# A change to a kernel

A Trainium2 kernel in raw Bass. Each change is traced through the code before it is run; then its result is given, and at the end why.

## The inputs

From the reference program:

~~~python
D_MODEL = 1024
BATCH = 1
SEQ = 256
DEPTH = 2
DEC_BATCH = 8
DEC_SEQ = 8
PAST_LEN = 2048
PAGE_SIZE = 128
N_EVEN = (DEPTH + 1) // 2
N_ODD = DEPTH // 2
NORM_EPS = 1e-6
MLA_HEADS = 8
MLA_NOPE = 64
MLA_ROPE = 32
MLA_V = 64
MLA_Q_RANK = 384
MLA_KV_RANK = 256
MLA_LAT = MLA_KV_RANK + MLA_ROPE
MLA_SCALE = (MLA_NOPE + MLA_ROPE) ** -0.5
ROPE_THETA = 10000.0
Q_BLOCK = 128
RWKV_HEADS = 8
RWKV_HEAD = 64
RWKV_DIM = RWKV_HEADS * RWKV_HEAD
RWKV_W_LORA = 64
RWKV_A_LORA = 64
RWKV_G_LORA = 128
RWKV_PROJ = 3 * RWKV_DIM + RWKV_W_LORA + RWKV_A_LORA + RWKV_G_LORA
RWKV_SPLITS = [RWKV_DIM, 2 * RWKV_DIM, 3 * RWKV_DIM, 3 * RWKV_DIM + RWKV_W_LORA, 3 * RWKV_DIM + RWKV_W_LORA + RWKV_A_LORA]
RWKV_LN_EPS = 64e-5
EVEN_IN = MLA_Q_RANK + MLA_LAT + RWKV_PROJ
EVEN_MIX = MLA_HEADS * MLA_V + RWKV_DIM
GLA_HEADS = 4
GLA_DK = 128
GLA_DV = 256
GLA_KDIM = GLA_HEADS * GLA_DK
GLA_VDIM = GLA_HEADS * GLA_DV
GLA_GATE_RANK = 16
GLA_GATE_NORM = 16.0
GLA_CHUNK = 64
D_FF = 2816
~~~

The reference program's inputs, by name, type and shape:

~~~text
x_prompt: float32 [1, 256, 1024]
x_sample: float32 [8, 8, 1024]
cache_mla: float32 [1, 160, 128, 288]
state_rwkv: float32 [1, 8, 8, 64, 64]
state_rwkv_shift: float32 [1, 8, 1792]
state_gla: float32 [1, 8, 4, 128, 256]
page_table: int32 [8, 16]
norm_mix_even: float32 [1, 1024]
norm_ffn_even: float32 [1, 1024]
w_in_even: float32 [1, 1024, 2464]
mla_q_norm: float32 [1, 384]
mla_kv_norm: float32 [1, 256]
mla_w_uq: float32 [1, 384, 768]
mla_w_uk: float32 [1, 256, 8, 64]
mla_w_uv: float32 [1, 256, 8, 64]
rwkv_mu: float32 [1, 1792]
rwkv_w0: float32 [1, 512]
rwkv_w2: float32 [1, 64, 512]
rwkv_a0: float32 [1, 512]
rwkv_a2: float32 [1, 64, 512]
rwkv_g2: float32 [1, 128, 512]
rwkv_k_k: float32 [1, 8, 64]
rwkv_k_a: float32 [1, 8, 64]
rwkv_r_k: float32 [1, 8, 64]
rwkv_ln_g: float32 [1, 8, 64]
rwkv_ln_b: float32 [1, 8, 64]
w_out_even: float32 [1, 1024, 1024]
ffn_w_gu_even: float32 [1, 1024, 5632]
ffn_w_down_even: float32 [1, 2816, 1024]
norm_mix_odd: float32 [1, 1024]
norm_ffn_odd: float32 [1, 1024]
w_in_odd: float32 [1, 1024, 3088]
gla_a2: float32 [1, 16, 512]
gla_ab: float32 [1, 512]
gla_norm: float32 [1, 4, 256]
w_out_odd: float32 [1, 1024, 1024]
moe_router: float32 [1, 1024, 8]
moe_w_gu: float32 [1, 8, 1024, 7168]
moe_w_down: float32 [1, 8, 3584, 1024]
final_norm: float32 [1024]
~~~

## The kernel

This version passes the check below. Parts that the changes do not touch are left out, as marked.

~~~python
from contextlib import ExitStack
import numpy as np
import concourse.bass as bass
from concourse import mybir
F32 = mybir.dt.float32
F32R = mybir.dt.float32r
I32 = mybir.dt.int32
ALU = mybir.AluOpType
ACT = mybir.ActivationFunctionType
AX_X = mybir.AxisListType.X
P = 128
D = 1024
DC = D // P
SEQ, NB, DS = 256, 8, 8
TOK = SEQ + NB * DS
TILES = [(0, P), (P, P), (2 * P, NB * DS)]
PAST, PAGE = 2048, 128
NPAGE = PAST // PAGE
H = 8
NOPE, ROPE, VD = 64, 32, 64
# ... lines 21 to 32 left out
DFF, DFE = 2816, 3584
# ... lines 34 to 49 left out
def constants():
# ... lines 51 to 54 left out
    f["ones"] = np.ones((P, P))
# ... lines 56 to 93 left out
    f["before"] = (i < j)
# ... lines 95 to 111 left out
def done(eng, ins, sig):
    ins.then_inc(sig.sem, 1)
# ... lines 114 to 116 left out
def model(nc, A, O):
# ... lines 118 to 129 left out
    def sbuf(scope, name, shape, dt=F32):
        names[0] += 1
        return scope.enter_context(nc.sbuf_tensor(f"{name}_{names[0]}", shape, dt))
    with ctx:
        CC, _ = constants()
        consts = sbuf(ctx, "consts", [P, sum(n for _, n in CC.values())])
        def C(name, rows=P, lo=0, hi=None):
            at, n = CC[name]
            return consts[0:rows, at + lo:at + (n if hi is None else hi)]
        vecs = sbuf(ctx, "vecs", [P, NVEC])
        def V(name, k=0, n=1):
            return vecs[:, VEC[name][0] + k:VEC[name][0] + k + n]
        xT = sbuf(ctx, "xT", [P, DC, TOK])
# ... lines 143 to 160 stand in the diff
            jobs = sbuf(mo, "jobs", [1, MAXJOB], I32)
# ... lines 162 to 168 stand in the diff
        for n in (3 * NE + 3, 192, 192, 3 * NE, 3 * NE, 3 * 8, NE, 24, 24, 24, 24, 8, 4):
            r_.append(hrow[:, at:at + n])
            at += n
        assert at <= 768
        r_l9, r_rank, r_mask, r_top = (r_[n].rearrange("p (i e) -> p i e", i=3) for n in (0, 3, 4, 5))
# ... lines 174 to 181 left out
        ps = [ctx.enter_context(nc.psum_tensor(f"bank{b}", [P, 512], F32)) for b in range(8)]
        dve_order, act_order, pool_order, stored = (Signal(ctx.enter_context(nc.semaphore(x))) for x in (
            "dve_order", "act_order", "pool_order", "stored"))
        def dv(v, ins):
            done(v, ins, dve_order)
        def ac(s, ins):
            done(s, ins, act_order)
        def po(g, ins):
            done(g, ins, pool_order)
        def store(eng, dst, src):
            eng.dma_start(dst, src).then_inc(stored.sem, 16)
            stored.n += 16
        def load(eng, dst, src, sig):
            eng.dma_start(dst, src).then_inc(sig.sem, 16)
            sig.n += 16
        class Linear:
            def __init__(self, name, tiles, banks):
                self.full, self.act, self.dve = sem(name + "_full"), sem(name + "_act"), sem(name + "_dve")
                self.tiles, self.banks = tiles, banks
                assert len(banks) % 2 == 0
# ... lines 202 to 223 left out
        def rms_steps(name, src, chunks, gain, dst, width, eps=EPS, bank=7, scratch=None):
            sq_ready, sum_ready, var_ready, rstd_ready = (sem(f"{name}_{x}") for x in ("sq", "sum", "var", "rstd"))
            def dve(v):
                dv(v, v.tensor_tensor(scratch[:, 0:chunks, :], src, src, ALU.mult))
# ... lines 228 to 232 left out
                for k in range(chunks):
                    last = v.scalar_tensor_tensor(out=dst[:, k, :], in0=src[:, k, :], scalar=gain[:, k:k + 1],
                                                  in1=rstd[:, :], op0=ALU.mult, op1=ALU.mult)
                dv(v, last)
            def pe(t):
                t.wait_ge(sq_ready, 1)
                for k in range(chunks):
                    mm = t.matmul(ps[bank][:, 0:TOK], C("ones"), scratch[:, k, :], start=(k == 0), stop=(k == chunks - 1))
# ... lines 241 to 249 left out
        def projection(name, w_dram, pieces, outs, src, norm=None):
            NS, NSP, NBK = 4, 3, 8
            with ExitStack() as st:
# ... lines 253 to 260 left out
                before = [sum(o[4] == outs[n][4] for o in outs[:n]) for n in range(len(outs))]
                def view(buf, slot, i):
                    n = pieces[i][1]
                    return buf[:, slot, 0:DC * n].rearrange("p (c n) -> p c n", c=DC)
# ... lines 265 to 272 left out
                with nc.Block() as block:
# ... lines 274 to 292 left out
                    def _(v):
                        if norm:
                            norm[0](v)
                        for i in range(len(pieces)):
                            if i < 2:
                                part = slice(DC // 2 * i, DC // 2 * (i + 1))
                                dv(v, v.tensor_copy(xhi[:, part, :], src[:, part, :]))
                                v.tensor_tensor(xlo[:, part, :], src[:, part, :], xhi[:, part, :].bitcast(F32), ALU.subtract).then_inc(x_split, 1)
# ... lines 301 to 305 left out
                    def _(t):
                        if norm:
                            norm[1](t)
                        for n, (piece, at, width, tile, _, _) in enumerate(outs):
                            if n == 0 or outs[n - 1][0] != piece:
                                t.wait_ge(split, piece + 1)
                            if n >= NBK:
                                t.wait_ge(taken[outs[n - NBK][4]], before[n - NBK] + 1)
# ... lines 314 to 325 left out
        with ExitStack() as ev:
# ... lines 327 to 330 left out
            with ExitStack() as ml:
# ... lines 332 to 341 left out
                with ExitStack() as st:
                    NS, NSP, NBK = 4, 3, 6
                    flat_h, flat_m = (x[:, :, :].rearrange("p c t -> p (c t)") for x in (hT, mixT))
                    xtok = [flat_h[:, 0:D], flat_h[:, D:2 * D], flat_m[:, 0:D]]
# ... lines 346 to 355 left out
                    ident_in, x_in = sem("ident_in"), [sem(f"x_in{i}") for i in range(3)]
# ... lines 357 to 366 left out
                    def piece_view(buf, slot, i):
                        n = pieces[i][1]
                        return buf[:, slot, 0:DC * n].rearrange("p (c n) -> p c n", c=DC)
                    with nc.Block() as block:
                        @block.sync
                        def _(sp):
                            w = A["w_in_even"][0].rearrange("(c p) n -> p c n", p=P)
                            def load_piece(i):
                                at, n = pieces[i]
                                if i >= NS:
                                    sp.wait_ge(split, i - NS + 1)
                                sp.dma_start(piece_view(ring, i % NS, i), w[:, :, at:at + n]).then_inc(landed[i % NS], 16)
                            sp.dma_start(consts[:, 0:257], A["consts"][:, 0:257]).then_inc(ident_in, 16)
                            for t in range(2):
                                sp.dma_start(xtok[t], A["x_prompt"][0, t * P:(t + 1) * P, :]).then_inc(x_in[t], 16)
                            sp.dma_start(xtok[2][0:64, :], A["x_sample"].rearrange("b t d -> (b t) d")).then_inc(x_in[2], 16)
                            for i in range(2):
                                load_piece(i)
                            load(sp, consts[:, 257:], A["consts"][:, 257:], consts_in)
                            for i in range(2, len(pieces)):
                                load_piece(i)
# ... lines 388 to 398 left out
                        def _(t):
                            t.wait_ge(ident_in, 16)
                            for g in range(6):
                                i, half = g // 2, g % 2
                                if half == 0:
                                    t.wait_ge(x_in[i], 16)
# ... lines 405 to 413 left out
                            for n, (piece, at, width, _) in enumerate(outs):
# ... lines 415 to 417 left out
                                if fresh and piece == SUM2_AT:
                                    t.wait_ge(sq2_ready, 1)
                                    for k in range(3):
                                        t.matmul(ps[6][:, 0:TOK], C("ones"), sq[:, k, :], start=(k == 0), stop=(k == 2))
                                    t.wait_ge(rt_ready, 1)
                                    for k in range(2):
                                        mm = t.matmul(ps[7][:, 0:TOK], C("ones"), sq[:, 3 + k, :], start=(k == 0), stop=(k == 1))
# ... lines 425 to 439 left out
                        def _(s):
# ... lines 441 to 466 left out
                            for i in range(1, len(pieces)):
                                split_hi(i)
                                if i == 1:
                                    s.wait_ge(sum_full, 1)
                                    s.activation(rstd[:, :], ps[7][:, 0:TOK], ACT.Sqrt, bias=C("eps"), scale=1.0 / D).then_inc(rt_ready, 1)
# ... lines 472 to 476 left out
                        def _(v):
# ... lines 478 to 494 left out
                            def take(piece):
                                for n, (p_, _, width, dst) in enumerate(outs):
                                    if p_ == piece:
                                        v.wait_ge(full, n + 1)
                                        ins = v.tensor_tensor(dst, ps[n % NBK][0:width, 0:TOK], rstd[0:width, :], ALU.mult)
                                        ins.then_inc(taken, 1)
# ... lines 501 to 566 left out
                with ExitStack() as qs:
                    qlT = sbuf(qs, "qlT", [P, 2, H, TOK])
                    qpT = sbuf(qs, "qpT", [P, 2, TOK])
                    with ExitStack() as st:
# ... lines 571 to 590 left out
                        with nc.Block() as block:
# ... lines 592 to 761 left out
                            def _(v):
# ... lines 763 to 781 left out
                                src = ps[7][0:2 * ROPE, :].rearrange("p (h b t) -> p b h t", h=H, b=NB)
                                v.tensor_copy(qsp[0:ROPE, 0:NB:2, :].rearrange("p b (h t) -> p b h t", h=H), src[0:ROPE, 0:NB:2])
                                v.tensor_copy(qodd.rearrange("p b (h t) -> p b h t", h=H), src[0:ROPE, 1:NB:2])
                                v.tensor_copy(qsp[ROPE:2 * ROPE, 1:NB:2, :].rearrange("p b (h t) -> p b h t", h=H), src[ROPE:2 * ROPE, 1:NB:2]).then_inc(q_turned, 1)
# ... lines 786 to 1007 left out
            with ExitStack() as rk:
# ... lines 1009 to 1018 left out
                with ExitStack() as st:
# ... lines 1020 to 1036 left out
                    with nc.Block() as block:
# ... lines 1038 to 1143 left out
                        def _(t):
# ... lines 1145 to 1175 left out
                            for n in range(9):
# ... lines 1177 to 1179 left out
                                src = (bF, kF, rwT)[n // 3]
# ... lines 1181 to 1192 left out
                with ExitStack() as st:
# ... lines 1194 to 1198 left out
                    with nc.Block() as block:
                        @block.tensor
                        def _(t):
                            n = xn = tn = dn = 0
                            for i, (lo, r) in enumerate(TILES):
# ... lines 1204 to 1220 left out
                                for li, s_ in enumerate(LEVELS[i]):
                                    lastlev = li == len(LEVELS[i]) - 1
                                    for g in range(2):
                                        t.wait_ge(x_ready, xn - 1 + g)
                                        if li:
                                            t.wait_ge(d_ready, dn - 1 + g)
# ... lines 1227 to 1241 left out
                        def _(v):
                            n = xn = tn = dn = 0
                            for i, (lo, r) in enumerate(TILES):
# ... lines 1245 to 1267 left out
                                for li, s_ in enumerate(LEVELS[i]):
# ... lines 1269 to 1275 left out
                                    for g in range(2):
                                        dn += 1
                                        v.wait_ge(d_full, dn)
# ... lines 1279 to 1284 left out
                with ExitStack() as st:
                    NCH = SEQ // RC
                    YB = (4, 7)
                    ST = sbuf(st, "ST", [P, NCH + 1, 4, RD])
# ... lines 1289 to 1295 left out
                    SN = S0T
# ... lines 1297 to 1305 left out
                    with nc.Block() as block:
                        @block.tensor
                        def _(t):
# ... lines 1309 to 1382 left out
                            for n in range(1 + NB):
                                if n >= 2:
                                    t.wait_ge(o_ready, n - 1)
                                for pr in range(4):
                                    src = ST[:, NCH, pr, :] if n == 0 else SN[:, n - 1, pr, :]
# ... lines 1388 to 1464 left out
        with ExitStack() as od:
            FC, GU, KG, HALF = DFF // P, DFF // 256, DC // 2, 2048
# ... lines 1467 to 1496 left out
            with ExitStack() as st:
# ... lines 1498 to 1502 left out
                dn = [(half, k, min(4, FC - k)) for half in range(2) for k in range(0, FC, 4)]
# ... lines 1504 to 1522 left out
                (hi_ready, split, full, used, dn_full, odd_act, odd_dve, x_added, x_hi, x_split, sq_ready, sum_full, root_ready,
                 m_hi, m_split, mean_full, ysq_ready, var_full, yroot_ready, yr_ready, yr_full, yr_taken, mix_ready,
                 gate_ready, gu_free, sil_ready, prod_ready, hhi_ready, hid_ready) = (sem(x) for x in (
# ... lines 1526 to 1549 left out
                with nc.Block() as block:
# ... lines 1551 to 1580 left out
                    def _(t):
# ... lines 1582 to 1609 left out
                        for i in range(GU0, DN0):
# ... lines 1611 to 1625 left out
                            mm.then_inc(used, 1)
                            if i == GU0:
                                t.wait_ge(sq_ready, 1)
                                t.matmul(ps[7][:, 0:TOK], C("ones"), sq[:, 0, :], start=True, stop=True).then_inc(sum_full, 1)
                        for i in range(DN0, ODD0):
                            half, k0, n = dn[i - DN0]
                            t.wait_ge(split, i + 1)
                            if half == 0:
                                t.wait_ge(gu_free, 2 * (GU - 1))
                                t.wait_ge(hid_ready, k0 + n)
# ... lines 1636 to 1643 left out
                            if k0 + n < FC:
                                mm.then_inc(used, 1)
                        for n, (piece, at, width, tile, _) in enumerate(outs):
# ... lines 1647 to 1690 left out
                            if n == 1:
                                t.wait_ge(sq_ready, 2)
                                t.matmul(ps[0][:, 0:TOK], C("ones"), sq[:, 0, :], start=True, stop=True).then_inc(sum_full, 1)
# ... lines 1694 to 1703 left out
                    def _(s):
# ... lines 1705 to 1709 left out
                        def x_part(k, gain, base):
                            s.wait_ge(x_added, base + k + 1)
# ... lines 1712 to 1727 left out
                        for i in range(3, PIECES):
# ... lines 1729 to 1737 left out
                            if i == 6:
                                s.wait_ge(sum_full, 1)
                                s.activation(rstd[:, :], ps[7][:, 0:TOK], ACT.Sqrt, bias=C("eps"), scale=1.0 / D).then_inc(root_ready, 1)
                            g = (i - 8) // 2
                            if i >= 8 and i % 2 == 0 and g < GU:
                                for j in range(2):
                                    s.wait_ge(gate_ready, 2 * g + j + 1)
                                    s.activation(hT[:, 4 + j, :], hT[:, j, :], ACT.Silu).then_inc(sil_ready, 1)
# ... lines 1746 to 1751 left out
                            if i == ODD0 + 2:
                                s.wait_ge(sum_full, 2)
                                s.activation(rstd[:, :], ps[0][:, 0:TOK], ACT.Sqrt, bias=C("eps"), scale=1.0 / D).then_inc(root_ready, 1)
                            if i == ODD0 + 4:
                                s.wait_ge(ab_ready, 1)
                                ac(s, s.activation(t2, t2, ACT.Exp, scale=-1.0))
                                ac(s, s.activation(t2, t2, ACT.Ln, bias=C("ones")[:, 0:1]))
# ... lines 1759 to 1770 left out
                        for k in range(0, DC, 2):
                            s.wait_ge(*taken(len(outs) - DC + k + 1))
                            ins = s.activation(gS[:, k:k + 2, :], gS[:, k:k + 2, :], ACT.Silu)
                            if k < 6:
                                ac(s, ins)
# ... lines 1776 to 1778 left out
                    def _(v):
# ... lines 1780 to 1783 left out
                        def x_add(m, bank, base):
                            v.tensor_tensor(xT[:, m, :], xT[:, m, :], ps[bank][:, 0:TOK], ALU.add).then_inc(x_added, 1)
                        def x_part(k, gain, base):
                            v.wait_ge(x_hi, base + k + 1)
# ... lines 1788 to 1832 left out
                        for i in range(3, PIECES):
# ... lines 1834 to 1845 left out
                            if gated:
                                b = 4 * (g % 2)
                                v.wait_ge(used, 2 * (g + 1))
# ... lines 1849 to 1872 left out
                            if gated:
                                v.wait_ge(gu_free, 2 * (g + 1))
                                for j in range(2):
                                    v.wait_ge(sil_ready, 2 * g + j + 1)
                                    v.tensor_tensor(hT[:, 6 + j, :], hT[:, 4 + j, :], hT[:, 2 + j, :], ALU.mult).then_inc(prod_ready, 1)
                                for j in range(2):
                                    n = 2 * g + j
                                    v.wait_ge(hhi_ready, n + 1)
                                    v.tensor_tensor(hlo[:, n, :], hT[:, 6 + j, :], hhi[:, n, :].bitcast(F32), ALU.subtract).then_inc(hid_ready, 1)
# ... lines 1882 to 1938 left out
            m_landed = [sem(f"moe_landed{n}") for n in range(NSM)]
            used, jobs_ready = sem("pieces_used"), sem("jobs_ready")
            (f_added, f_sq, f_acc, f_gained, f_sums, f_root, f_rms, f_rows, f_act, f_dve) = (
# ... lines 1942 to 1944 left out
            FORDER = [0, 2, 4, 6, 1, 3, 5, 7]
            flat_ring = m_ring[:, :, :].rearrange("p s n -> p (s n)")
            f_x, f_s = (flat_ring[:, n * DC * TOK:(n + 1) * DC * TOK].rearrange("p (c t) -> p c t", c=DC) for n in range(2))
            f_sum, f_tmp = (flat_ring[:, 2 * DC * TOK + n * TOK:2 * DC * TOK + (n + 1) * TOK] for n in range(2))
            f_r = f_tmp[:, 0:3]
# ... lines 1950 to 1975 stand in the diff
                NS, NSP = 4, 3
                ring2 = sbuf(st, "out_ring", [P, NS, DC * P])
                whi = sbuf(st, "out_w_hi", [P, NSP, DC * P], F32R)
                wlo = sbuf(st, "out_w_lo", [P, NSP, DC * P], F32R)
# ... lines 1980 to 2014 left out
                with nc.Block() as block:
                    @block.sync
                    def _(sp):
# ... lines 2018 to 2025 left out
                        for m in range(4):
                            sp.wait_ge(us_taken, 2 * m + 2)
                            for b in (m, 4 + m):
                                store(sp, O["new_gla_sample"][0, b].rearrange("h k v -> k h v"), Ss[:, b, :, :])
# ... lines 2030 to 2045 stand in the diff
                        rest = sp.value_load(njobs[0:1, 0:1], min_val=1, max_val=7)
                        with sp.Fori(0, rest) as j:
                            load_job(sp.value_load(jobs[0:1, bass.ds(j + STATIC, 1)], min_val=0, max_val=NE - 1), j, STATIC, 0)
                        for i, (lo, r) in enumerate(TILES):
# ... lines 2050 to 2055 left out
                    def _(t):
# ... lines 2057 to 2130 left out
                        for i, (lo, r) in enumerate(TILES):
                            mm = t.matmul(ps[LB[i]][0:r, NE:NE + 1], acc[:, lo:lo + r], C("ones")[:, 0:1], start=True, stop=True)
# ... lines 2133 to 2135 left out
                        def gather(s_, bank):
                            for i, (lo, r) in enumerate(TILES):
                                for y in range(4):
                                    mm = t.matmul(ps[bank][SL * y:SL * y + SL, 0:256], m_sel[0:r, i, SL * s_:SL * s_ + SL], row[0:r, i, 256 * y:256 * (y + 1)],
                                                  start=(i == 0), stop=(i == 2), tile_position=(0, SL * y))
# ... lines 2141 to 2149 left out
                        for i, (lo, r) in enumerate(TILES):
                            for k in range(i + 1):
                                rk_ = TILES[k][1]
                                lhs = C("before", r, 0, r) if k == i else C("ones", rk_, 0, r)
                                t.matmul(ps[1][0:r, i * NE:(i + 1) * NE], lhs, r_mask[0:rk_, k, :], start=(k == 0), stop=(k == i))
                        for k in range(3):
                            rk_ = TILES[k][1]
                            mm = t.matmul(ps[1][:, 3 * NE:4 * NE], C("ones", rk_), r_mask[0:rk_, k, :], start=(k == 0), stop=(k == 2))
# ... lines 2158 to 2160 left out
                        t.sem_inc(used, NSM)
# ... lines 2162 to 2164 left out
                        for s_ in range(SG):
                            gather(s_, 3 + s_)
                        SB, DB = [6, 7, 3, 4], [6, 7, 2]
                        def scatter(z, banks=SB):
                            for s_ in range(SG):
                                for y in range(4):
                                    part = slice(SL * y, SL * y + SL)
                                    mm = t.matmul(ps[banks[y]][:, 0:TOK], Y[part, s_, z * P:(z + 1) * P], selT[part, s_, :], start=(s_ == 0), stop=(s_ == SG - 1), tile_position=(SL * y, 0))
                            mm.then_inc(yo_full, 1)
                        def job(j, base):
                            def count(per, c):
                                return per * j + (per * base + c)
                            again = not (isinstance(j, int) and j == 0)
                            looped = not isinstance(j, int)
                            x_in = m_x[:, 1 if looped else j % 2]
                            def first(a, g, k, s_):
                                if a == 0 and g == 0 and k == 0:
                                    t.wait_ge(x_ready, count(SG, s_ + 1))
                                    if s_ == 0 and again:
                                        t.wait_ge(st_ready, count(SG, 0))
                                    if s_ == 2 and again:
                                        t.wait_ge(y_ready, count(SG, -2))
                            def products(act, banks, k, s_, slot, at, w, start, stop, before=None):
                                for g3 in range(SG):
                                    if before:
                                        before(g3)
                                    for y in range(4):
# ... lines 2192 to 2208 stand in the diff
                                        t.wait_ge(y_ready, count(SG, 0))
# ... lines 2210 to 2217 stand in the diff
                                        t.wait_ge(st_ready, count(SG, 1))
# ... lines 2219 to 2226 stand in the diff
                                        t.wait_ge(st_ready, count(SG, 2 + s_))
# ... lines 2228 to 2249 stand in the diff
                            job(j, 0)
                        t.wait_ge(jobs_ready, 1)
                        rest = t.value_load(njobs[0:1, 0:1], min_val=1, max_val=7)
                        with t.Fori(0, rest) as j:
                            job(j, STATIC)
                        t.wait_ge(y_ready, t.snap(SG * rest + SG * STATIC))
                        t.wait_ge(st_ready, t.snap(SG * rest + SG * STATIC))
                        t.wait_ge(x_ready, t.snap(SG * rest + SG * (STATIC + 1)))
                        for z in range(2):
                            scatter(z, FSB[z])
                        for n, c in enumerate((0, 2, 1, 3, 4, 6, 5, 7)):
                            t.wait_ge(f_gained, FORDER.index(c) + 1)
                            if n == 0:
                                t.wait_ge(f_added, 4)
                            if n == 4:
                                t.wait_ge(f_added, DC)
                            for i, (lo, r) in enumerate(TILES):
# ... lines 2267 to 2276 stand in the diff
                            if i >= NSP:
                                s.wait_ge(full, i - NSP + 1)
                            s.wait_ge(landed[i % NS], 16 * (i // NS + 1))
                            s.activation(whi[:, i % NSP, :], ring2[:, i % NS, :], ACT.Copy).then_inc(hi_ready, 1)
                        def mix_hi(n):
# ... lines 2282 to 2324 left out
                        s.activation(r_rms, r_l9[:, :, NE], ACT.Sqrt, bias=C("eps"), scale=1.0 / D).then_inc(rt_ready, 1)
# ... lines 2326 to 2331 left out
                        for i, (lo, r) in enumerate(TILES):
                            s.activation(gate[0:r, i, 0:NE], gate[0:r, i, 0:NE], ACT.Exp, scale=r_rms[0:r, i:i + 1])
                            ins = s.activation(r_top[0:r, i, 1:2], r_top[0:r, i, 1:2], ACT.Exp, scale=r_rms[0:r, i:i + 1])
                        ins.then_inc(ex_out, 1)
                        def silu_job(j, base):
                            def count(per, c):
                                return per * j + (per * base + c)
# ... lines 2339 to 2358 stand in the diff
                        for j in range(STATIC):
                            silu_job(j, 0)
                        s.wait_ge(jobs_ready, 1)
                        rest = s.value_load(njobs[0:1, 0:1], min_val=1, max_val=7)
                        with s.Fori(0, rest) as j:
                            silu_job(j, STATIC)
# ... lines 2365 to 2369 left out
                        s.wait_ge(f_sums, 1)
                        for i, (lo, r) in enumerate(TILES):
                            last = s.activation(f_r[0:r, i:i + 1], ps[5][0:r, i:i + 1], ACT.Sqrt, bias=C("eps", r), scale=1.0 / D)
# ... lines 2373 to 2378 left out
                    def _(v):
# ... lines 2380 to 2461 left out
                        def row_out(n):
                            v.wait_ge(rh_full, n + 1)
                            i, r = n // 2, TILES[n // 2][1]
                            v.tensor_scalar(row[0:r, i, 512:D], ps[RB[n]][0:r, :], r_rms[0:r, i:i + 1], None, ALU.mult).then_inc(rh_dve, 1)
# ... lines 2466 to 2477 left out
                        for s_ in range(SG):
# ... lines 2479 to 2482 left out
                        dv(v, v.tensor_tensor_scan(r_order, C("ones", P, 0, 24), r_over, 0.0, ALU.mult, ALU.add))
                        dv(v, v.tensor_scalar(njobs[0:1, 0:1], r_order[0:1, 23:24], float(NE - STATIC), None, ALU.add))
# ... lines 2485 to 2514 left out
                            last.then_inc(yo_added, 1)
                        def hidden_job(j, base):
                            def count(per, c):
                                return per * j + (per * base + c)
# ... lines 2519 to 2533 stand in the diff
                                    y_add(z, count(2, z - 1))
                            for k, (lo, r) in enumerate(TILES):
                                last = v.tensor_scalar(selg[0:r, k, :, :].rearrange("p s (y t) -> p s y t", t=SL),
                                                       C("slots", r).rearrange("p (s o t) -> p s o t", o=1, t=SL).to_broadcast([r, SG, 4, SL]),
                                                       slotno[0:r, k, column(j, base)], gate[0:r, k, column(j, base)], ALU.is_equal, ALU.mult)
                            last.then_inc(selg_ready, 1)
# ... lines 2540 to 2554 stand in the diff
                        for j in range(STATIC):
                            hidden_job(j, 0)
                        rest = v.value_load(njobs[0:1, 0:1], min_val=1, max_val=7)
                        with v.Fori(0, rest) as j:
                            hidden_job(j, STATIC)
                        for n, c in enumerate(FORDER):
                            if n % 4 == 0:
                                v.wait_ge(yo_full, v.snap(2 * rest + (2 * STATIC - 1 + n // 4)))
                            v.tensor_tensor(xT[:, c, :], xT[:, c, :], ps[FSB[n // 4][n % 4]][:, 0:TOK], ALU.add).then_inc(f_added, 1)
                            if n == 2:
                                v.wait_ge(f_sq, 2)
                                dv(v, v.tensor_tensor(f_sum, f_s[:, FORDER[0], :], f_s[:, FORDER[1], :], ALU.add))
                            if n > 2:
                                v.wait_ge(f_sq, n)
                                dv(v, v.tensor_tensor(f_sum, f_sum, f_s[:, FORDER[n - 1], :], ALU.add))
                        v.wait_ge(f_sq, DC)
                        v.tensor_tensor(f_sum, f_sum, f_s[:, FORDER[DC - 1], :], ALU.add).then_inc(f_acc, 1)
# ... lines 2572 to 2576 left out
                        for i, (lo, r) in enumerate(TILES):
                            v.tensor_scalar(row[0:r, i, 512:D], ps[FRB[1][i]][0:r, :], f_r[0:r, i:i + 1], None, ALU.mult).then_inc(f_dve, 1)
        mixers.close()
_OUTS = [("y_prompt", (1, SEQ, D)), ("y_sample", (NB, DS, D)), ("new_mla_prompt", (1, 1, SEQ, LAT)), ("new_mla_sample", (1, NB, DS, LAT)),
# ... lines 2581 to 2596 left out
~~~

## The check

Each version is built for the chip and then run in the instruction-level simulator with its race detector on. The run must end, and the outputs must be finite and agree with the reference within bounds. A version can fail by a data race, a semaphore race, a deadlock, NaN or inf, wrong values, a read of memory that it has not written, or a refusal by the build. The simulator fills memory that was never written with NaN and refuses most reads of bytes that still belong to an earlier tile. The race detector takes semaphore waits and drains, with what follows from them, as order. Queue order serves between TensorE's matmuls and transposes, except in the row-tile case below; on another engine it does not order a compute instruction's write after an earlier compute instruction's read, whatever the distance. It also counts as data races, when nothing orders them, two engines on one PSUM bank and 32-partition quadrant, reads included; two matmuls from different row tiles of one tiling mode into one bank and quadrant; and two Pool instructions in which different Q7 cores both read or both write the same 16 partitions, the cores being counted from each operand's start partition. A wait on an engine's compute instruction covers its earlier compute instructions. Most reads of SBUF or PSUM bytes last written under another tensor's name are refused, padding included.

## Change 1, to the kernel above

~~~diff
--- before.py
+++ after.py
@@ -143,18 +143,18 @@
         rstd = sbuf(ctx, "rstd", [P, TOK])
         M_SLOT, NSM, M_EARLY = 2048, 14, 3
         CAP, SG, SL = 96, 3, 32
-        GW, NG, GP = 1024, 4, 8
+        WIDE = [2048, 1536]
         FT = DFE // P
-        FIRST_DN = 28
+        FIRST_DN = 4 * DC
         M_PIECES = FIRST_DN + FT // 2
         STATIC = NE - 1
-        assert M_PIECES % NSM == 0
+        USES = [len(range(n, M_PIECES, NSM)) for n in range(NSM)]
+        assert STATIC * M_PIECES % NSM == 0
         with ExitStack() as mo:
             row = sbuf(mo, "rowH", [P, 3, D])
-            sil = sbuf(mo, "sil", [P, SG, 256])
+            sil = sbuf(mo, "sil", [P, SG, 512])
             selg = sbuf(mo, "selg", [P, 3, SG, P])
-            selT = sbuf(mo, "selT", [P, SG, TOK])
-            gap = sbuf(mo, "gap", [P, 3072 - SG * 256 - 9 * P - SG * TOK])
+            gap = sbuf(mo, "gap", [P, 3072 - SG * 512 - 9 * P])
             m_ring = sbuf(mo, "ring", [P, NSM, M_SLOT])
             slotno = sbuf(mo, "slotno", [P, 3, MAXJOB])
             gate = sbuf(mo, "gate", [P, 3, MAXJOB])
@@ -162,7 +162,8 @@
             njobs = sbuf(mo, "njobs", [1, 8], I32)
             m_sel = sbuf(mo, "sel", [P, 3, CAP])
             m_x = sbuf(mo, "x", [P, 2, SG, DC, SL])
-            hrow = sbuf(mo, "hrow", [P, 768])
+            hrow = sbuf(mo, "hrow", [P, SG * 512])
+            selT = sbuf(mo, "selT", [P, SG, TOK])
             m_h = sbuf(mo, "hid", [P, SG, FT, SL])
             Y = sbuf(mo, "Y", [P, SG, 256])
         at, r_ = 0, []
@@ -1950,26 +1951,23 @@
             (sel_ready, selg_ready, xg_full, x_ready, st_full, st_ready, sil_ready, h_ready, hid_ready, y_ready, yo_full, yo_added) = (
                 sem(f"moe_{x}") for x in ("sel_ready", "selg_ready", "gathered", "x_ready", "sel_turned", "selT_ready", "silu_ready",
                                           "hidden_ready", "hid_ready", "y_ready", "scattered", "y_added"))
-            def load_piece(sp, gu, dn, i):
-                s_ = i % NSM
+            def load_piece(sp, gu, dn, i, s_):
                 if i < FIRST_DN:
-                    g, a, k0, nk, w = piece_of(i)
-                    src = gu[:, k0:k0 + nk, a, g * GW:g * GW + w]
+                    g, a, k = piece_of(i)
+                    sp.dma_start(m_ring[:, s_, 0:WIDE[g]], gu[:, k, a, WIDE[0] * g:WIDE[0] * g + WIDE[g]]).then_inc(m_landed[s_], 16)
                 else:
-                    g, b, nk = (i - FIRST_DN) // 4, 2 * ((i - FIRST_DN) % 4), 2
-                    src = dn[g * GW:g * GW + 4 * quarter(g), :].rearrange("(p b) n -> p b n", p=P)[:, b:b + 2, :]
-                sp.dma_start(m_ring[:, s_, :].rearrange("p (c n) -> p c n", c=nk), src).then_inc(m_landed[s_], 16)
+                    g, b = (0, 2 * (i - FIRST_DN)) if i < FIRST_DN + DC else (1, 2 * (i - FIRST_DN - DC))
+                    src = dn[WIDE[0] * g:WIDE[0] * g + WIDE[g], :].rearrange("(p b) n -> p b n", p=P)[:, b:b + 2, :]
+                    sp.dma_start(m_ring[:, s_, :].rearrange("p (c n) -> p c n", c=2), src).then_inc(m_landed[s_], 16)
             def expert_weights(e):
                 if isinstance(e, int):
                     return A["moe_w_gu"][0, e].rearrange("(p c) (a n) -> p c a n", p=P, a=2), A["moe_w_down"][0, e]
                 return (A["moe_w_gu"][0, bass.ds(e, 1)].rearrange("e (p c) (a n) -> p (e c) a n", p=P, a=2),
                         A["moe_w_down"][0, bass.ds(e, 1)].rearrange("e f n -> (e f) n"))
             def piece_of(i):
-                if i < 24:
-                    return i // GP, i % GP // 4, 2 * (i % 4), 2, GW
-                return 3, (i - 24) // 2, 4 * (i % 2), 4, DFE - 3 * GW
+                return i // (2 * DC), i // DC % 2, i % DC
             def quarter(g):
-                return GW // 4 if g < 3 else (DFE - 3 * GW) // 4
+                return WIDE[g] // 4
             def column(j, base):
                 return slice(j + base, j + base + 1) if isinstance(j, int) else bass.ds(j + base, 1)
             with ExitStack() as st:
@@ -2030,16 +2028,17 @@
                         sp.wait_ge(mix_ready, 6)
                         gu, dn = expert_weights(0)
                         for i in range(M_EARLY):
-                            load_piece(sp, gu, dn, i)
+                            load_piece(sp, gu, dn, i, i)
                         sp.wait_ge(stored.sem, stored_all)
                         sp.wait_ge(rh_full, 6)
                         for i in range(M_EARLY, NSM):
-                            load_piece(sp, gu, dn, i)
+                            load_piece(sp, gu, dn, i, i)
                         def load_job(e, j, base, first_piece):
                             gu, dn = expert_weights(e)
                             for i in range(first_piece, M_PIECES):
-                                sp.wait_ge(used, M_PIECES * j + (M_PIECES * base + i + 1))
-                                load_piece(sp, gu, dn, i)
+                                wrap = NSM - M_PIECES % NSM if not isinstance(j, int) and i < M_PIECES % NSM else 0
+                                sp.wait_ge(used, M_PIECES * j + (M_PIECES * base + i + 1 + wrap))
+                                load_piece(sp, gu, dn, i, i % NSM if not isinstance(j, int) else (M_PIECES * j + i) % NSM)
                         for j in range(STATIC):
                             load_job(j, j, 0, NSM if j == 0 else 0)
                         sp.wait_ge(jobs_ready, 1)
@@ -2192,17 +2191,20 @@
                                         mm = t.matmul(ps[banks[g3]][SL * y:SL * y + SL, 0:w], act[:, g3, k, :], m_ring[:, slot, at + y * w:at + (y + 1) * w],
                                                       start=start, stop=stop, tile_position=(0, SL * y))
                                 return mm
+                            def landed_piece(i):
+                                t.wait_ge(m_landed[slot(i)], 16 * (USES[i % NSM] * j + STATIC * M_PIECES // NSM + i // NSM + 1) if looped
+                                          else 16 * ((M_PIECES * j + i) // NSM + 1))
+                            def slot(i):
+                                return i % NSM if looped else (M_PIECES * j + i) % NSM
                             for i in range(FIRST_DN):
-                                g, a, k0, nk, w = piece_of(i)
-                                t.wait_ge(m_landed[i % NSM], count(48, 16 * (i // NSM + 1)))
-                                if g >= 1 and k0 == 0:
-                                    t.wait_ge(sil_ready if a == 0 else h_ready, count(NG, g))
-                                if i == 4 and again:
+                                g, a, k = piece_of(i)
+                                landed_piece(i)
+                                if g == 1 and k == 0:
+                                    t.wait_ge(sil_ready if a == 0 else h_ready, count(2, 1))
+                                if i == 3 and again:
                                     t.wait_ge(yo_added, count(2, 0))
-                                for q in range(nk):
-                                    k = k0 + q
-                                    mm = products(x_in, [3 * a, 3 * a + 1, 3 * a + 2], k, 0, i % NSM, q * w, quarter(g), k == 0, k == DC - 1,
-                                                  before=(lambda s_: first(a, g, k, s_)))
+                                mm = products(x_in, [3 * a, 3 * a + 1, 3 * a + 2], k, 0, slot(i), 0, quarter(g), k == 0, k == DC - 1,
+                                              before=(lambda s_: first(a, g, k, s_)))
                                 mm.then_inc(used, 1)
                                 if i < 2 and again:
                                     if i == 0:
@@ -2210,8 +2212,8 @@
                                     else:
                                         t.wait_ge(yo_added, count(2, -1))
                                     scatter(i)
-                                if i in (8, 10, 12):
-                                    s_ = (8, 10, 12).index(i)
+                                if i in (5, 7, 9):
+                                    s_ = (5, 7, 9).index(i)
                                     if s_ == 0:
                                         t.wait_ge(selg_ready, count(1, 1))
                                     if s_ == 2:
@@ -2219,8 +2221,8 @@
                                     for n, (lo, r) in enumerate(TILES):
                                         mm = t.transpose(ps[6 + s_ % 2][:, lo:lo + r], selg[0:r, n, s_, :], C("ident", r, 0, r))
                                     mm.then_inc(st_full, 1)
-                                if i in (14, 17, 20) and not looped:
-                                    s_ = (14, 17, 20).index(i)
+                                if i in (12, 17, 22) and not looped:
+                                    s_ = (12, 17, 22).index(i)
                                     if s_ == 0:
                                         t.wait_ge(sel_ready, count(1, 2))
                                     if s_ < 2:
@@ -2228,22 +2230,22 @@
                                     else:
                                         t.wait_ge(x_ready, count(SG, SG + 1))
                                     gather(s_, 7 - s_ % 2)
-                            t.wait_ge(sil_ready, count(NG, NG))
+                            t.wait_ge(sil_ready, count(2, 2))
                             if looped:
                                 t.wait_ge(st_ready, count(SG, SG))
                             else:
                                 t.wait_ge(x_ready, count(SG, 2 * SG))
                             for d in range(FT // 2):
                                 i = FIRST_DN + d
-                                t.wait_ge(m_landed[i % NSM], count(48, 16 * (i // NSM + 1)))
-                                if 2 * d % GP == 0:
-                                    t.wait_ge(hid_ready, count(NG, 2 * d // GP + 1))
+                                landed_piece(i)
+                                if d in (0, DC):
+                                    t.wait_ge(hid_ready, count(2, d // DC + 1))
                                 for q in range(2):
-                                    mm = products(m_h, DB, 2 * d + q, 0, i % NSM, q * D, D // 4, d == 0 and q == 0, d == FT // 2 - 1 and q == 1)
+                                    mm = products(m_h, DB, 2 * d + q, 0, slot(i), q * D, D // 4, d == 0 and q == 0, d == FT // 2 - 1 and q == 1)
                                 mm.then_inc(used, 1)
                                 if d in (7, 8, 9) and looped:
                                     if d == 7:
-                                        t.wait_ge(h_ready, count(NG, NG))
+                                        t.wait_ge(h_ready, count(2, 2))
                                         t.wait_ge(sel_ready, count(1, 2))
                                     gather(d - 7, d - 4)
                         for j in range(STATIC):
@@ -2267,10 +2269,11 @@
                                 mm = t.transpose(ps[FRB[c // 4][i]][0:r, c % 4 * P:(c % 4 + 1) * P], f_x[:, c, lo:lo + r], C("ident"))
                             if n % 4 == 3:
                                 mm.then_inc(f_rows, 1)
-                        t.wait_ge(f_acc, 1)
-                        for i, (lo, r) in enumerate(TILES):
-                            mm = t.matmul(ps[5][0:r, i:i + 1], f_sum[:, lo:lo + r], C("ones")[:, 0:1], start=True, stop=True)
-                        mm.then_inc(f_sums, 1)
+                            if n == 6:
+                                t.wait_ge(f_acc, 1)
+                                for i, (lo, r) in enumerate(TILES):
+                                    mm = t.matmul(ps[5][0:r, i:i + 1], f_sum[:, lo:lo + r], C("ones")[:, 0:1], start=True, stop=True)
+                                mm.then_inc(f_sums, 1)
                     @block.scalar
                     def _(s):
                         def split_hi(i):
@@ -2339,20 +2342,18 @@
                             def silu(g, last_piece):
                                 s.wait_ge(used, count(M_PIECES, NSM + last_piece + 1))
                                 if g or not (isinstance(j, int) and j == 0):
-                                    s.wait_ge(h_ready, count(NG, g))
+                                    s.wait_ge(h_ready, count(2, g))
                                 for s_ in range(SG):
                                     ins = s.activation(sil[:, s_, 0:quarter(g)], ps[s_][:, 0:quarter(g)], ACT.Silu)
                                 ins.then_inc(sil_ready, 1)
                             def sel_out(s_):
                                 s.wait_ge(st_full, count(SG, s_ + 1))
                                 s.activation(selT[:, s_, :], ps[6 + s_ % 2][:, 0:TOK], ACT.Copy).then_inc(st_ready, 1)
-                            silu(0, 3)
                             sel_out(0)
+                            silu(0, 7)
                             sel_out(1)
-                            silu(1, 11)
                             sel_out(2)
-                            silu(2, 19)
-                            silu(3, 25)
+                            silu(1, 23)
                             s.wait_ge(used, count(M_PIECES, NSM + M_PIECES))
                             for bank, s_ in ((2, 2), (6, 0), (7, 1)):
                                 s.activation(Y[:, s_, :], ps[bank][:, 0:256], ACT.Copy).then_inc(y_ready, 1)
@@ -2519,15 +2520,15 @@
                             def hidden(g, last_piece):
                                 n = quarter(g)
                                 v.wait_ge(used, count(M_PIECES, NSM + last_piece + 1))
-                                v.wait_ge(sil_ready, count(NG, g + 1))
+                                v.wait_ge(sil_ready, count(2, g + 1))
                                 if g or not (isinstance(j, int) and j == 0):
-                                    v.wait_ge(hid_ready, count(NG, g))
+                                    v.wait_ge(hid_ready, count(2, g))
                                 for s_ in range(SG):
-                                    ins = v.tensor_tensor(hrow[:, 256 * s_:256 * s_ + n], sil[:, s_, 0:n], ps[3 + s_][:, 0:n], ALU.mult)
+                                    ins = v.tensor_tensor(hrow[:, 512 * s_:512 * s_ + n], sil[:, s_, 0:n], ps[3 + s_][:, 0:n], ALU.mult)
                                 ins.then_inc(h_ready, 1)
-                                v.wait_ge(h_ready, count(NG, g + 1))
+                                v.wait_ge(h_ready, count(2, g + 1))
                                 for s_ in range(SG):
-                                    ins = v.transpose(m_h[:, s_, GP * g:GP * g + n // SL, :], hrow[:, 256 * s_:256 * s_ + n].rearrange("p (r b) -> p b r", r=SL))
+                                    ins = v.transpose(m_h[:, s_, 16 * g:16 * g + n // SL, :], hrow[:, 512 * s_:512 * s_ + n].rearrange("p (r b) -> p b r", r=SL))
                                 ins.then_inc(hid_ready, 1)
                             if not (isinstance(j, int) and j == 0):
                                 for z in range(2):
@@ -2540,15 +2541,13 @@
                             for k, (lo, r) in enumerate(TILES):
                                 last = v.tensor_scalar(m_sel[0:r, k, :], C("slots", r), slotno[0:r, k, column(j, base + 1)], 1.0, ALU.is_equal, ALU.mult)
                             last.then_inc(sel_ready, 1)
-                            hidden(0, 7)
                             if isinstance(j, int):
                                 x_turn((j + 1) % 2, 0, 7, count(SG, SG + 1))
-                            hidden(1, 15)
+                            hidden(0, 15)
                             if isinstance(j, int):
                                 x_turn((j + 1) % 2, 1, 6, count(SG, SG + 2))
                                 x_turn((j + 1) % 2, 2, 7, count(SG, SG + 3))
-                            hidden(2, 23)
-                            hidden(3, 27)
+                            hidden(1, 31)
                             if not isinstance(j, int):
                                 for s_ in range(SG):
                                     x_turn(1, s_, 3 + s_, count(SG, SG + s_ + 1))
~~~

### Trace

1. The hunks in order.
- Constants: `WIDE = [2048, 1536]`, `FIRST_DN` 28 to 32, `M_PIECES` 42 to 46, `USES`. `sil` widens to 512 per group, and `gap` shrinks.
- `hrow` widens to `SG * 512`, and `selT` moves behind it.
- `load_piece` takes a slot. Gate/up pieces become one k by up to 2048 columns; down pieces split 8 + 6.
- Sync: slots rotate, with `wrap` in the loop.
- TensorE job: `landed_piece`, `slot`, new trip numbers for scatter waits, transposes and gathers, and counts per 2 instead of `NG`.
- Tail: the `f_sums` matmuls move to n == 6.
- ScalarE: two `silu` calls, with `sel_out(0)` first.
- VectorE: two `hidden` calls, with `x_turn` 0 ahead of the first.

2. Sizes. `FT` = 3584/128 = 28, so 32 + 14 = 46 pieces, and 46 % 14 = 4. The 24-wide overflow row, `njobs` (`NE - STATIC` = 1) and `max_val=7` agree with NE = 8, STATIC = 7. Then 7 · 46 = 322 = 23 · 14, and the assert holds. `USES` is 4 for slots 0..3 and 3 for the others.

3. Does a load overwrite a piece still in use? In static jobs, global piece G = 46j + i goes to slot G % 14. `used` starts at 14 through `t.sem_inc(used, NSM)`, so `used >= G + 1` means pieces up to G − 14 are consumed. G = 14 waits for 15, which is piece 0. In the loop the slot is i % 14. For i = 0 the previous holder is piece 42 of the job before, needing 14 + 46J − 4 + 1 = 46J + 11; `wrap` = 10 gives exactly 46J + 11. For i = 3 both sides give 46J + 14. For i = 4 the holder in the loop was piece 32 of the job before, and 46J + 5 covers exactly that piece. For i = 13 the holder is piece 41, while the wait covers piece 45. For i = 45 the wait covers piece 31, same slot 3. On the first looped trip, i = 0 waits for static piece 318, already loaded, so no cycle forms.

4. Do the `m_landed` counts fit? Static waits are 16 · (G // 14 + 1), and each slot lands 23 times by G = 321. A looped wait is 16 · (`USES` · j + 23 + i // 14 + 1). Piece 0 of trip 0 asks for use 24; piece 42, same slot, asks for 27; piece 0 of trip 1 asks for 4 + 23 + 1 = 28. Slot 4: piece 32 asks for 26, and the next trip's piece 4 for 27. Each slot has one DMA in flight, since its successor waits on `used` after the consumer's landed wait. The Trainium skill warns that DMAs in flight sharing a semaphore can fill each other's count; that does not arise here.

5. Operands. Gate w is 512 or 384; an output of `[32, 512]` fp32 is exactly one 2 KiB bank, which is the Trainium skill's PSUM limit for one matmul. Columns end at 2048 or 1536, matching what the DMA wrote into the slot. DFE = 2048 + 1536, so the source slice stays inside.

6. Hidden layout. Quarter y sits on partitions 32y.., and column r·16 + b of the quarter is transposed to partition 32y + r, chunk b. The hidden index is 512y + 16r + b = 16p + b, matching `(p b)` of `dn[0:2048]`. For g = 1, n = 384 gives 12 blocks and 12p + b, matching 1536 rows; chunks 16..27 fill `m_h`. Piece 32 + d with d = 0..7 carries b = 0..14, and d = 8..13 carries b = 0..10; `2 * d + q` agrees with both. `hid_ready` is awaited at d = 0 and d = 8, where the halves begin.

7. Piece numbers in waits. Group 0 gate is pieces 0..7, up 8..15; group 1 gate is 16..23, up 24..31. `silu(0, 7)`, `hidden(0, 15)`, `silu(1, 23)`, `hidden(1, 31)` match. At i = 16 `sil_ready` 1 frees banks 0..2, and at i = 24 `h_ready` 1 frees banks 3..5.

8. Banks 6 and 7 in a static job. Scatters follow pieces 0 and 1 into 6, 7, 3, 4; `yo_added` 2j is awaited at i = 3, ahead of the transpose at 5 and up pieces at 8. Transposes: i = 5 bank 6, i = 7 bank 7, i = 9 bank 6 after `st_ready` 1. Gather 0 at i = 12 into bank 7 waits `st_ready` 2, so `sel_out(1)` has read it. Gather 1 at 17 into bank 6 waits `st_ready` 3. Gather 2 at 22 into bank 7 waits for `x_turn` 0. Down writes 6 and 7 after `x_ready` 2·SG, and bank 2 after `sil_ready` 2. A looped job waits `st_ready` 3 instead; its gathers into 3..5 wait for both `hidden` reads.

9. Can the new orders on ScalarE and VectorE lock? `sel_out(0)` needs the transpose at i = 5, which needs `selg_ready`, issued before any `x_turn`. `x_turn` 0 needs gather 0 at i = 12, needing `st_ready` 2, needing `silu(0, 7)`, needing only piece 7 and the former job's `h_ready`. `hidden(0, 15)` needs piece 15, which TensorE reaches without waiting on it. `x_turn` 2 needs gather 2 at i = 22, before the `h_ready` wait at 24, already met. No cycle.

10. Reuse of `sil`, `hrow`, `selT`. `silu(1)` waits `h_ready` 1 before overwriting `sil`; `hidden(1)` waits `hid_ready` 1 before `hrow`. `selT` is rewritten after `st_full`, raised behind the scatters on TensorE. Each is written under its own name before being read.

11. Moved addresses. The front block still totals 3072 words (1536 + 1152 + 384), so ring, job tables, `m_x` and `hrow` keep their starts. Earlier tensors may lie under `selT` and `m_h`; their first writes follow pieces 5 and 15, whose loads follow `stored_all` and `rh_full` 6. `selg` moves 768 words and is written earlier; what lies under it is in left-out lines. Growth is 1728 words; the SBUF total cannot be formed.

12. Tail. At n = 6 TensorE waits `f_acc`, fed by all adds and squares; neither visibly depends on the second `f_rows`. `f_added` DC was met at n = 4, so bank 5's scatter result is consumed. `f_rows` at n = 7 still rides its own transpose.

13. The riskiest new access is a looped load into slots 0..3; `wrap` = 10 lands exactly on the last reader. The remaining doubt is the unseen address overlap and space. No fault follows from the printed lines, so a pass is forecast.

Verdict before the run: it passes the check (chance of passing: 83 in 100).

### Result

The version passed the check. It also gave the right result on a Trainium2 chip.

## Why change 1 passed

A near version failed with a data race:

~~~text
RaceCondition: Single-core race (core 0)
READ(ring_9) without proper synchronization with prior op WRITE(ring_9) that updates moe_landed4_305 to 64, but this READ only waited on moe_landed4_305 >= 48 since its last clear or decrement (2 increments before that are not counted). The prior op is SDMA packets on HWDGE queue of SP (qSPDynamicHW) engines 0,1,2,3,4,5,6,7,8,9,10,11,12,13,14,15 (#323 on engine 0).
[cut]
~~~

From that version to this one:

~~~diff
--- before.py
+++ after.py
@@ -2037,6 +2037,6 @@
                             gu, dn = expert_weights(e)
                             for i in range(first_piece, M_PIECES):
-                                later = M_PIECES - NSM if not isinstance(j, int) and i < M_PIECES % NSM else 0
-                                sp.wait_ge(used, M_PIECES * j + (M_PIECES * base + i + 1 + (NSM - M_PIECES % NSM if later else 0)))
+                                wrap = NSM - M_PIECES % NSM if not isinstance(j, int) and i < M_PIECES % NSM else 0
+                                sp.wait_ge(used, M_PIECES * j + (M_PIECES * base + i + 1 + wrap))
                                 load_piece(sp, gu, dn, i, i % NSM if not isinstance(j, int) else (M_PIECES * j + i) % NSM)
                         for j in range(STATIC):
@@ -2193,5 +2193,5 @@
                                 return mm
                             def landed_piece(i):
-                                t.wait_ge(m_landed[i % NSM], 16 * (USES[i % NSM] * j + STATIC * M_PIECES // NSM + i // NSM + 1) if looped
+                                t.wait_ge(m_landed[slot(i)], 16 * (USES[i % NSM] * j + STATIC * M_PIECES // NSM + i // NSM + 1) if looped
                                           else 16 * ((M_PIECES * j + i) // NSM + 1))
                             def slot(i):
~~~

In static jobs a piece is stored in slot `(M_PIECES * j + i) % NSM`, and 46 % 14 = 4, so from job 1 the slot differs from `i % NSM`. The count `(M_PIECES * j + i) // NSM + 1` is right only on the semaphore of that rotated slot. `t.wait_ge(m_landed[slot(i)], ...` pairs the two; in a loop `slot(i)` is `i % NSM`, which the sync queue uses there too.

The near version waited on `m_landed[i % NSM]`. Job 1, piece 0 is global piece 46, in slot 4. Slot 4 lands pieces 4, 18, 32, 46, so this load raises `moe_landed4_305` to 64. The wait went to slot 0's semaphore for 64, already reached by piece 42. The last wait on slot 4's semaphore had been for job 0's piece 32, at 48. This matches the message exactly; that the reader is piece 0 of job 1 is likely, since the message does not name it.

The rule, from the message and the Trainium skill's DMA page: data has landed once the full increment of that DMA's own semaphore has been awaited, and here the read had waited on that semaphore only for 48.

Reuse is kept by `used`: in the loop, `wrap` = 10 makes i = 0 wait for 46J + 11, past the previous piece 42. The near version's `later` expression gave the same number.

The trace in hindsight. The forecast was right. Step 4 decided it: its counts are correct (23 landings per slot; 24, 27, 28 for slot 0; 26, 27 for slot 4). It never quotes the index `m_landed[slot(i)]`, and step 13 ranks the looped `wrap` as riskiest, while the near version broke on that index.

Step 3 is false at "46J + 5 covers exactly that piece": the previous piece 32 needs only 14 + 46(J − 1) + 33 = 46J + 1; 46J + 5 reaches piece 36.

Step 1 is false at "`gap` shrinks": it was 3072 − 768 − 1152 − 960 = 192 words and becomes 3072 − 1536 − 1152 = 384, since `selT` left the front block. Step 11 uses the right 384.

Step 11 left address overlap and space to left-out lines; the pass settles both for the build and the simulator, and the chip run gave the right result.

To carry over. When a ring's piece count stops being a multiple of its slots, check that the landing wait takes both its semaphore index and its count from the same rotated slot the load used, from the second job onward.
